# A change to a kernel

A Trainium2 kernel in raw Bass. Each change is traced through the code before it is run; then its result is given, and at the end why.

## The inputs

From the reference program:

~~~python
D_MODEL = 1024
BATCH = 1
SEQ = 128
DEPTH = 1
DEC_BATCH = 1
DEC_SEQ = 1024
PAST_LEN = 128
GRID_W = 64
CHUNK = 128
EPS = 1e-6
SSD_HEADS = 8
SSD_HEADDIM = 64
SSD_WIDTH = SSD_HEADS * SSD_HEADDIM
SSD_GROUPS = 2
SSD_STATE = 128
SSD_CONV = 5
XBC_DIM = SSD_WIDTH + 2 * SSD_GROUPS * SSD_STATE
RET_HEADS = 8
RET_KDIM = 64
RET_VDIM = 64
RET_QK_WIDTH = RET_HEADS * RET_KDIM
RET_V_WIDTH = RET_HEADS * RET_VDIM
ROPE_BASE = 10000.0
MIX_WIDTH = SSD_WIDTH + RET_V_WIDTH
PROJ_WIDTH = SSD_WIDTH + XBC_DIM + 2 * SSD_HEADS + 2 * RET_QK_WIDTH + 2 * RET_V_WIDTH
PEER_HEADS = 8
PEER_NKEYS = 128
PEER_EXPERTS = PEER_NKEYS * PEER_NKEYS
PEER_QDIM = 256
PEER_HALF = PEER_QDIM // 2
PEER_TOPK = 16
PEER_BLOCK = 128
kernel_name = 'hybrid_ssd_retention_peer_diffusion_step'
~~~

The reference program's inputs, by name, type and shape:

~~~text
x_prompt: float32 [1, 128, 1024]
x_sample: float32 [1, 1024, 1024]
state_ssd_fwd: float32 [1, 1, 8, 64, 128]
state_ssd_bwd: float32 [1, 1, 8, 64, 128]
state_ret_fwd: float32 [1, 1, 8, 64, 64]
state_ret_bwd: float32 [1, 1, 8, 64, 64]
c: float32 [1, 1024]
c_ctx: float32 [1024]
w_mod: float32 [1, 1024, 6144]
b_mod: float32 [1, 6144]
ln1_w: float32 [1, 1024]
w_in: float32 [1, 1024, 3600]
conv_w: float32 [1, 5, 1024]
conv_b: float32 [1, 1024]
dt_bias_f: float32 [1, 8]
dt_bias_b: float32 [1, 8]
a_log_f: float32 [1, 8]
a_log_b: float32 [1, 8]
d_skip: float32 [1, 8]
ssm_norm_w: float32 [1, 512]
ret_logit_f: float32 [1, 8]
ret_logit_b: float32 [1, 8]
ret_gn_w: float32 [1, 512]
ret_gn_b: float32 [1, 512]
w_out: float32 [1, 1024, 1024]
ln2_w: float32 [1, 1024]
peer_wq: float32 [1, 1024, 2048]
peer_keys: float32 [1, 8, 2, 128, 128]
peer_u: float32 [1, 16384, 1024]
peer_v: float32 [1, 16384, 1024]
lnf_w: float32 [1024]
~~~

## The kernel

This version passes the check below. Parts that the changes do not touch are left out, as marked.

~~~python
from contextlib import ExitStack
import numpy as np
import concourse.bass as bass
from concourse import mybir
F32 = mybir.dt.float32
F32R = mybir.dt.float32r
U32 = mybir.dt.uint32
ALU = mybir.AluOpType
ACT = mybir.ActivationFunctionType
AXX = mybir.AxisListType.X
UPTO = 99
P = 128
D = 1024
KD = D // P
# ... lines 15 to 17 left out
DENSE = NT - GT
TE = DENSE * P
HEADS = 8
# ... lines 21 to 28 left out
NKEY = 128
TOPK = 16
NSEL = HEADS * TOPK
NEG = -1e30
LOW = -3.0e38
class Chain:
    def __init__(self, eng, sem):
        self.eng, self.sem, self.base, self.n, self.per = eng, sem, 0, 0, None
    def step(self, n):
# ... lines 38 to 40 left out
        if self.per is None:
# ... lines 42 to 226 left out
def project_in(nc, g):
# ... lines 228 to 233 left out
    with ExitStack() as ctx:
# ... lines 235 to 428 left out
        def _(dve):
            dve.sem_inc(pre_free, 2)
            dve.sem_inc(acc_free, 2)
            def rest_x(n, s):
                dve.wait_ge(wx_hi_ready, n + 1)
                dve.tensor_tensor(wx_lo[s][:], wx[s][:], f(wx_hi[s][:]), ALU.subtract).then_inc(wx_lo_ready, 1)
            def rest_t(j):
                dve.wait_ge(wt_hi_ready, j + 1)
                dve.tensor_tensor(wt_lo[j % 2][:], wt[j % 2][:], f(wt_hi[j % 2][:]), ALU.subtract).then_inc(wt_lo_ready, 1)
            for q in range(T // TG):
                cols = slice(q * TG, (q + 1) * TG)
                dve.wait_ge(h_hi_ready, q + 1)
                dve.tensor_tensor(g.hT_lo[:, :, cols], g.hT[:, :, cols], f(h_hi[:, :, cols]), ALU.subtract).then_inc(h_lo_ready, 1)
# ... lines 442 to 465 left out
            dve.tensor_tensor(wd_lo[:], wd[:], f(wd_hi[:]), ALU.subtract).then_inc(wd_lo_ready, 1)
# ... lines 467 to 489 left out
def decay_terms(nc, g):
    with ExitStack() as ctx:
# ... lines 492 to 533 left out
        def _(dve):
# ... lines 535 to 543 left out
            own.link(dve.tensor_scalar(c[:], w[:], 1.0, None, ALU.subtract))
# ... lines 545 to 561 left out
            own.link(dve.tensor_tensor(c[:], g.ps[2][:, 0:16 * NR].rearrange("p (r c) -> p r c", r=NR), cum[:], ALU.subtract))
# ... lines 563 to 594 left out
def backward_states(nc, g):
    with ExitStack() as ctx:
# ... lines 597 to 661 left out
        def _(dve):
# ... lines 663 to 665 left out
            def step(n, s, t, a, b):
# ... lines 667 to 677 left out
                own.link(dve.tensor_tensor(v4(out, 0), v4(rp[:], 0), v4(rt[:], 0), ALU.subtract))
# ... lines 679 to 717 left out
def forward_scan(nc, g):
    with ExitStack() as ctx:
# ... lines 720 to 839 left out
        def _(dve):
# ... lines 841 to 850 left out
            def step(n, s, seq, b):
# ... lines 852 to 892 left out
                link(dve.tensor_tensor(h8(r[:]), h8(r[:]), heads_bcast(mean[:]), ALU.subtract))
# ... lines 894 to 910 left out
                link(dve.tensor_tensor(r[:], r[:], gb[:], ALU.add))
                link(dve.tensor_tensor(ycat[:, W_:], r[:], gate[:, 1, :], ALU.mult))
                dve.sem_inc(ycat_ready, 1)
            def mix(n, s):
                dve.wait_ge(out_done, n + 1)
                gain = lambda q: g1[:, bass.ds((n + 7) // 8, 1), q * 512:(q + 1) * 512].rearrange("p o (k c) -> p (o k) c", c=P)
                for q in range(2):
                    dve.tensor_tensor(gained[:, 4 * q:4 * q + 4, :], g.ps[6 + q][:].rearrange("p (k c) -> p k c", c=P), gain(q), ALU.mult).then_inc(mixchain, 1)
                dve.wait_ge(mixchain, n * 3 + 2)
                dve.tensor_tensor(xt[s][:].rearrange("p (k c) -> p k c", c=P), xt[s][:].rearrange("p (k c) -> p k c", c=P), gained, ALU.add).then_inc(mixchain, 1)
                dve.wait_ge(mixchain, n * 3 + 3)
                dve.sem_inc(mixed, 1)
            steps(dve, step)
            mix(NT - 1, 0)
        @block.tensor
        def _(pe):
            pe.wait_ge(small, 7 * 16)
            def step(n, s, seq, b):
                first = isinstance(n, int)
                pe.wait_ge(loaded[s], (n // 2) * 80 + 80)
                if not first:
                    pe.wait_ge(state_ready, n)
                qk = W_ + 2 * P
                for gr in range(2):
                    mm = pe.matmul(g.ps[4][:, gr * P:(gr + 1) * P], bc[s][:, gr, :], bc[s][:, 2 + gr, :], start=True, stop=True)
                mm.then_inc(st_done, 1)
                for c in range(16):
                    mm = pe.transpose(g.ps[c // 4][0:HD, (c % 4) * P:(c % 4 + 1) * P], rec[s][:, qk + c * HD:qk + (c + 1) * HD], g.ident[:])
                mm.then_inc(qkT_done, 1)
                for q in range(4):
                    if q == 3:
                        pe.wait_ge(qkT_ready, n * 4 + 4)
                    segment(pe, g, q, g.ps[(5, 6, 7, 0)[q]], n).then_inc(seg_done, 1)
                for h in range(HEADS):
                    mm = pe.matmul(g.ps[1 + h // 4][:, (h % 4) * P:(h % 4 + 1) * P], qkT[:, 8 + h, :], qkT[:, h, :], start=True, stop=True)
                mm.then_inc(sr_done, 1)
                pe.wait_ge(dec_ready, n * 4 + 1)
                if not first:
                    project(n - 1)
                if not first:
                    pe.wait_ge(out_stored, 64)
                pe.wait_ge(zeroed, 1)
                for gr in range(2):
                    c = bc[s][:, 2 + gr, :]
                    cols = slice(gr * 256, (gr + 1) * 256)
                    pe.matmul(g.ps[3][:, cols], c, sf[:, cols], start=True, stop=True)
                    pe.matmul(g.ps[5][:, cols], c, g.SB[:, bass.ds(b, 1), cols].rearrange("p o c -> p (o c)"), start=True, stop=True)
                pe.wait_ge(M_ready, n + 1)
                if not first:
                    pe.wait_ge(mixed, n + 2)
                for h in range(HEADS):
                    cols = slice(h * HD, (h + 1) * HD)
                    mm = pe.matmul(g.ps[6][:, cols], M[:, h, :], rec[s][:, cols], start=True, stop=True)
                mm.then_inc(ssd_done, 1)
                pe.wait_ge(weighed, n * 3 + 3)
                for h in range(HEADS):
                    pe.matmul(g.ps[(7, 0)[h // 4]][:, (h % 4) * P:(h % 4 + 1) * P], qkT[:, h, :],
                              sr[:, h].rearrange("p f d -> p (f d)"), start=True, stop=True)
                pe.wait_ge(Mr_ready, n + 1)
                for h in range(HEADS):
                    cols = slice(h * HD, (h + 1) * HD)
                    mm = pe.matmul(g.ps[4][:, cols], Mr[:, h, :], zvg[s][:, W_ + h * HD:W_ + (h + 1) * HD], start=True, stop=True)
                mm.then_inc(ret_done, 1)
                for gr in range(2):
                    cols = slice(gr * 256, (gr + 1) * 256)
                    pe.matmul(g.ps[1][:, cols], rec[s][:, W_ + gr * P:W_ + (gr + 1) * P], xw[:, cols], start=True, stop=True)
                for h in range(HEADS):
                    cols = slice(h * HD, (h + 1) * HD)
                    k = rec[s][:, qk + W_ + h * HD:qk + W_ + (h + 1) * HD]
                    mm = pe.matmul(g.ps[2][0:HD, cols], k, vw[:, cols], start=True, stop=True)
                mm.then_inc(new_states, 1)
            def project(n):
                pe.wait_ge(ycat_ready, n + 1)
                for k in range(KD):
                    mm = pe.transpose(g.ps[(3, 5)[k // 4]][:, (k % 4) * P:(k % 4 + 1) * P], ycat[:, k * P:(k + 1) * P], g.ident[:])
                mm.then_inc(yT_done, 1)
                pe.wait_ge(yT_ready, n + 1)
                for q in range(2):
                    for k in range(KD):
                        mm = pe.matmul(g.ps[6 + q][:], yT[:, k, :], wo[:, k, q * 512:(q + 1) * 512], start=(k == 0), stop=(k == KD - 1))
# ... lines 991 to 997 stand in the diff
            z = dve.max(best_of(i)[:, 8 * r:8 * r + 8], values(i))
        link(z)
        dve.memset(pad[:], 0.0)
        for i in range(lists):
            z = dve.max_index(place_of(i)[:, 8 * r:8 * r + 8], best_of(i)[:, 8 * r:8 * r + 8], values(i))
        link(z)
        if r == 0:
            dve.memset(pad[:], 0.0)
# ... lines 1006 to 1011 stand in the diff
    f = lambda ap: ap.bitcast(F32)
    with ExitStack() as ctx:
        sb = lambda n, s, d=F32: ctx.enter_context(nc.sbuf_tensor(n, s, d))
        sems = []
        sem = lambda n: new_sem(nc, ctx, f"sl_{n}", sems)
        hg_hi, hg_lo = sb("hg_hi", [P, KD, GT * P], F32R), sb("hg_lo", [P, KD, GT * P], F32R)
        w, w_lo = zip(*(twin(nc, ctx, f"wq{i}", [P, KD, P]) for i in range(2)))
        w_hi = [sb(f"wq_hi{i}", [P, KD, P], F32R) for i in range(2)]
        pad = sb("slpad", [P, 1])
        qT = [g.big[:, 4608 + i * T:4608 + (i + 1) * T] for i in range(2)]
        sc = [g.big[:, 4608 + (2 + i) * T:4608 + (3 + i) * T] for i in range(2)]
        keys = g.big[:, 4608 + 4 * T:4608 + 4 * T + NL * NKEY].rearrange("p (h c) -> p h c", h=NL)
        keys_in, w_loaded = sem("keys"), [sem("w0"), sem("w1")]
        h_hi_ready, h_lo_ready, w_hi_ready, w_lo_ready = sem("hhi"), sem("hlo"), sem("whi"), sem("wlo")
        q_done, q_copied, s_done, s_copied, searched = sem("q"), sem("qc"), sem("s"), sem("sc"), sem("searched")
        turned, rows_copied, chain = sem("turned"), sem("rows"), sem("chain")
        ctx.callback(clear_sems, nc, sems)
        block = ctx.enter_context(nc.Block())
        halves = lambda j: (g.hT[:, j, 0:GT * P], g.hT[:, j, GT * P:T])
        @block.sync
        def _(sp):
            for j in range(2):
                sp.dma_start(w[j][:], g.wq_blocks[j]).then_inc(w_loaded[j], 16)
            sp.dma_start(keys, g.keys_T).then_inc(keys_in, 16)
            for j in range(2, NL):
                sp.wait_ge(q_done, 3 * (j - 1))
                sp.dma_start(w[j % 2][:], g.wq_blocks[j]).then_inc(w_loaded[j % 2], 16)
        @block.scalar
        def _(act):
            def split_w(j):
                act.wait_ge(w_loaded[j % 2], 16 * (j // 2 + 1))
                act.activation(w_hi[j % 2][:], w[j % 2][:], ACT.Copy).then_inc(w_hi_ready, 1)
            def copy_scores(j):
                for m in range(3):
                    act.wait_ge(s_done, 3 * j + m + 1)
                    if m == 0 and j >= 2:
                        act.wait_ge(searched, j - 1)
                    act.activation(sc[j % 2][:, m * 3 * P:(m + 1) * 3 * P], g.ps[6 + (3 * j + m) % 2][:, 0:3 * P], ACT.Copy).then_inc(s_copied, 1)
            split_w(0)
            for k in range(KD):
                few, many = halves(k)
                act.activation(hg_hi[:, k, :], few, ACT.Copy)
                act.activation(g.h_hi[:, k, :], many, ACT.Copy).then_inc(h_hi_ready, 1)
            split_w(1)
            for j in range(NL):
                for c, (a, b) in enumerate(CH):
                    act.wait_ge(q_done, 3 * j + c + 1)
                    if c == 0 and j >= 2:
                        act.wait_ge(s_done, 3 * (j - 1))
                    act.activation(qT[j % 2][:, a:b], g.ps[3 * (j % 2) + c][:, 0:b - a], ACT.Copy).then_inc(q_copied, 1)
                if j >= 1:
                    copy_scores(j - 1)
                if j + 2 < NL:
                    split_w(j + 2)
            copy_scores(NL - 1)
            for q in range(GT):
                for i in range(2):
                    act.wait_ge(turned, 2 * q + i + 1)
                    act.activation(g.hrow[:, q, i * 512:(i + 1) * 512], g.ps[2 * q + i][:], ACT.Copy).then_inc(rows_copied, 1)
        @block.gpsimd
        def _(pool):
            for j in range(NL):
                pool.wait_ge(w_hi_ready, j + 1)
                pool.tensor_tensor(w_lo[j % 2][:], w[j % 2][:], f(w_hi[j % 2][:]), ALU.subtract).then_inc(w_lo_ready, 1)
        @block.vector
        def _(dve):
            own = Chain(dve, chain)
            for k in range(KD):
                few, many = halves(k)
                dve.wait_ge(h_hi_ready, k + 1)
                dve.tensor_tensor(hg_lo[:, k, :], few, f(hg_hi[:, k, :]), ALU.subtract)
                dve.tensor_tensor(g.h_lo[:, k, :], many, f(g.h_hi[:, k, :]), ALU.subtract).then_inc(h_lo_ready, 1)
            for j in range(NL):
                dve.wait_ge(s_copied, 3 * j + 3)
                top_rounds(dve, own.link, pad, lambda t: sc[j % 2][:, t * P:(t + 1) * P], lambda t: g.best[:, t, j, :],
                           lambda t: g.place[:, t, j * TOPK:(j + 1) * TOPK], NT)
                dve.sem_inc(searched, 1)
        @block.tensor
        def _(pe):
            def query(j):
# ... lines 1092 to 1126 left out
NE = NKEY
H1, BODY = 48, 8
H2 = H1 + DENSE * BODY
# ... lines 1130 to 1139 left out
def hidden_and_gates(nc, g):
# ... lines 1141 to 1143 left out
    with ExitStack() as ctx:
# ... lines 1145 to 1149 left out
        uw, u_hi, u_lo = pair("uw", [P, KD, P]), pair("u_hi", [P, KD, P], F32R), pair("u_lo", [P, KD, P], F32R)
        so = pair("so", [P, HALF])
        sel3, iota, pad = sb("sel3", [P, 3, TE]), sb("iota", [P, P]), sb("hgpad", [P, 1])
        cand = g.big[:, 4608:6656].rearrange("p (h a b) -> p h a b", h=HEADS, a=TOPK)
        hit = g.big[:, 6656:8704].rearrange("p (s a) -> p s a", a=TOPK)
        placef = g.big[:, 8704:8960].rearrange("p (h s k) -> p h s k", s=2, k=TOPK)
# ... lines 1156 to 1158 left out
        pos = g.big[:, 9600:9728].bitcast(U32)
# ... lines 1160 to 1167 left out
        u_hi_ready, u_lo_ready, s_done, act_done = sem("uhi"), sem("ulo"), sem("s"), sem("act")
# ... lines 1169 to 1172 left out
        i16 = iota[:, 0:TOPK].unsqueeze(1).broadcast_to([P, NSEL, TOPK])
        spread = lambda s: placef[:, :, s, :].unsqueeze(2).broadcast_to([P, HEADS, TOPK, TOPK])
# ... lines 1175 to 1177 left out
        def _(sp):
            sp.dma_start(uw[0][:], g.u_T[0]).then_inc(u_loaded[0], 16)
            sp.dma_start(uw[1][:], g.u_T[1]).then_inc(u_loaded[1], 16)
            sp.dma_start(iota[:], g.iota_d).then_inc(small, 16)
            sp.sem_inc(so_stored[0], 16)
            sp.sem_inc(so_stored[1], 16)
            def store(e, b):
                sp.wait_ge(act_done, e * 2 + b + 1)
                sp.dma_start(g.s_d[bass.ds(e, 1), :, b * HALF:(b + 1) * HALF].rearrange("o p t -> p (o t)"), so[b][:]).then_inc(so_stored[b], 16)
            def load(e, s):
                sp.wait_ge(u_lo_ready, e - 1)
                sp.dma_start(uw[s][:], g.u_T[bass.ds(e, 1)].rearrange("o p k c -> p (o k) c")).then_inc(u_loaded[s], 16)
            load(2, 0)
            load(3, 1)
            with sp.Fori(0, NE // 2 - 2) as j:
                for s in range(2):
                    for b in range(2):
                        store(j * 2 + s, b)
                    load(j * 2 + (s + 4), s)
            for e in range(NE - 4, NE):
                for b in range(2):
                    store(e, b)
            for b in range(2):
                sp.wait_ge(so_stored[b], 16 * (NE + 1))
        @block.scalar
        def _(act):
            def split_u(e, s, j):
                act.wait_ge(u_loaded[s], j * 16 + 16)
                act.activation(u_hi[s][:], uw[s][:], ACT.Copy).then_inc(u_hi_ready, 1)
            def gelu(e, s):
                for b in range(2):
                    act.wait_ge(s_done, e * 2 + b + 1)
                    act.wait_ge(so_stored[b], e * 16 + 16)
                    act.activation(so[b][:], g.ps[4 + 2 * s + b][:, 0:HALF], ACT.Gelu_apprx_tanh).then_inc(act_done, 1)
            def plain(e, s, j):
                gelu(e, s)
                split_u(e + 2, s, j + 1)
            split_u(0, 0, 0)
            split_u(1, 1, 0)
            act.sem_inc(copied, 2 * R)
            act.sem_inc(g_stored, 16)
            plain(0, 0, 0)
            plain(1, 1, 0)
            with act.Fori(1, H1 // 2 - 1) as j:
                plain(j * 2, 0, j)
                plain(j * 2 + 1, 1, j)
            act.wait_ge(top_ready, 1)
            act.activation(topv, topv, ACT.Exp).then_inc(exp_done, 1)
            plain(H1 - 2, 0, H1 // 2 - 1)
            plain(H1 - 1, 1, H1 // 2 - 1)
            for d in range(DENSE):
                act.wait_ge(turned, d + 1)
                act.activation(sel3[:, :, d * P:(d + 1) * P], g.ps[d % 4][:, 0:3 * P].rearrange("p (c t) -> p c t", c=3),
                               ACT.Copy).then_inc(sel_copied, 1)
            def evacuate(d, i, q):
                r = d * PER + 4 * i + q
                if i == 0 and q == 0:
                    act.wait_ge(g_stored, d * 16 + 16)
                for b in range(2):
                    act.wait_ge(prod, r * 2 + b + 1)
                    t = (4 * i + q) * G + b * (G // 2)
                    act.activation(out[:, :, t:t + G // 2].rearrange("p c t -> p t c"),
                                   g.ps[2 * (q % 2) + b][:].rearrange("p (t c) -> p t c", c=P), ACT.Copy).then_inc(copied, 1)
            with act.Fori(0, DENSE) as d:
                for k in range(BODY):
                    e, s = d * BODY + (H1 + k), k % 2
                    j = d * (BODY // 2) + (H1 + k) // 2
                    if k < 4:
                        for q in range(4):
                            evacuate(d, k, q)
                    plain(e, s, j)
                    if k == 3:
                        act.wait_ge(copied, d * (2 * PER) + 2 * PER + 2 * R)
                        act.dma_start(g.gates_d.rearrange("b a t -> a b t")[:, :, bass.ds(d * P, P)], out).then_inc(g_stored, 16)
            plain(H2, 0, H2 // 2)
            plain(H2 + 1, 1, H2 // 2)
            act.wait_ge(dots_done, GT * NSEL)
            act.activation(g.dots, g.dots, ACT.Gelu_apprx_tanh).then_inc(gelu_done, 1)
            with act.Fori(H2 // 2 + 1, NE // 2 - 1) as j:
                plain(j * 2, 0, j)
                plain(j * 2 + 1, 1, j)
            gelu(NE - 2, 0)
            gelu(NE - 1, 1)
            act.wait_ge(g_stored, 16 * (DENSE + 1))
        @block.gpsimd
# ... lines 1263 to 1273 stand in the diff
                if e < H1:
                    turn = slots_between(U1, 8, H1 - 3, e)
                else:
                    turn = range(min(u_slot(e), GT * NSEL), min(u_slot(e + 1), GT * NSEL))
                for n in turn:
                    if n >= NU:
                        pool.wait_ge(dots_done, n - NU + 1)
                    gather(n, g.u_rows, n // NSEL, n % NSEL)
                if e == H2 + 3:
                    pool.wait_ge(dots_done, GT * NSEL)
                for n in slots_between(V1, H2 + 3, NE - 1, e):
# ... lines 1285 to 1296 stand in the diff
                z.then_inc(dots_done, 1)
            def dots(n, many):
                for i in range(n, min(n + many, GT * NSEL)):
                    dot(i)
                return n + many
            def choose(t, n, many):
                dve.tensor_copy(placef.rearrange("p h s k -> p (h s) k"), g.place[:, t])
# ... lines 1304 to 1312 stand in the diff
                link(dve.tensor_scalar(ab[:, 1], pos, 15, None, ALU.bitwise_and))
                link(dve.tensor_copy(abf, ab))
                h4 = hit.rearrange("p (h k) a -> p h k a", h=HEADS)
                for s in range(2):
# ... lines 1317 to 1325 stand in the diff
                if t == GT - 1:
                    for q in range(GT):
                        link(dve.tensor_scalar(first[:, q], idx[:, q, 0], float(NKEY), None, ALU.mult))
                        link(dve.tensor_tensor(g.pick[q], first[:, q], idx[:, q, 1], ALU.add))
# ... lines 1330 to 1335 stand in the diff
            link(dve.reciprocal(den, den))
            link(dve.tensor_tensor(every, every, den.unsqueeze(2).broadcast_to([P, NT * HEADS, TOPK]), ALU.mult))
            for q in range(GT):
                z = dve.tensor_copy(g.gate01[q], topv[:, q])
            link(z)
            dve.sem_inc(sel_ready, 1)
            dve.wait_ge(sel_copied, DENSE)
            numbers = iota[:].unsqueeze(1).broadcast_to([P, G, P])
            def group(r):
                s = r % R
                if r >= R:
                    dve.wait_ge(prod, 2 * (r - R) + 2)
                for q in range(G):
                    t = r * G + q
                    dve.tensor_scalar(one[s][:, q], iota[:], sel3[:, 0, t:t + 1], sel3[:, 2, t:t + 1], ALU.is_equal, ALU.mult)
                dve.tensor_tensor(two[s], numbers, sel3[:, 1, r * G:(r + 1) * G].unsqueeze(2).broadcast_to([P, G, P]),
                                  ALU.is_equal).then_inc(pair_ready, 1)
            for d in range(DENSE):
                for k in range(BODY):
# ... lines 1355 to 1365 stand in the diff
                    z = dve.tensor_scalar(g.hrow[:, q], rows[n % NU], g.coef[:, q, i:i + 1], None, ALU.mult)
                else:
                    dve.wait_ge(added, n - 1)
                    z = dve.scalar_tensor_tensor(g.hrow[:, q], rows[n % NU], g.coef[:, q, i:i + 1], g.hrow[:, q], ALU.mult, ALU.add)
                z.then_inc(added, 1)
        @block.tensor
        def _(pe):
            def half(e, s, b, first=False):
                if b == 0:
                    pe.wait_ge(u_lo_ready, e + 1)
                if not first:
                    pe.wait_ge(act_done, e * 2 + (b - 3))
                for k in range(KD):
                    for i, (u, h) in enumerate(((u_hi, g.h_hi), (u_hi, g.h_lo), (u_lo, g.h_hi))):
                        mm = pe.matmul(g.ps[4 + 2 * s + b][:, 0:HALF], u[s][:, k, :], h[:, k, b * HALF:(b + 1) * HALF],
                                       start=(k == 0 and i == 0), stop=(k == KD - 1 and i == 2))
                mm.then_inc(s_done, 1)
            def hidden(e, s, first=False):
                half(e, s, 0, first)
                half(e, s, 1, first)
            def product(d, i, q):
                r = d * PER + 4 * i + q
                pe.wait_ge(pair_ready, r + 1)
                for b in range(2):
                    pe.wait_ge(copied, r * 2 + b + 1)
                    for c in range(G // 2):
                        mm = pe.matmul(g.ps[2 * (q % 2) + b][:, c * P:(c + 1) * P], one[q % R][:, b * (G // 2) + c], two[q % R][:, b * (G // 2) + c],
                                       start=True, stop=True)
                    mm.then_inc(prod, 1)
            hidden(0, 0, True)
            hidden(1, 1, True)
            with pe.Fori(1, H1 // 2) as j:
                hidden(j * 2, 0)
                hidden(j * 2 + 1, 1)
            pe.wait_ge(sel_ready, 1)
            for d in range(DENSE):
                if d >= 4:
                    pe.wait_ge(sel_copied, d - 3)
                for c, x in enumerate((idx[:, GT + d, 0], idx[:, GT + d, 1], topv[:, GT + d])):
                    mm = pe.transpose(g.ps[d % 4][:, c * P:(c + 1) * P], x, g.ident[:])
                mm.then_inc(turned, 1)
            pe.wait_ge(sel_copied, DENSE)
            with pe.Fori(0, DENSE) as d:
                for k in range(BODY):
                    e, s = d * BODY + (H1 + k), k % 2
                    for b in range(2):
                        if k < 4:
                            product(d, k, 2 * b)
                            product(d, k, 2 * b + 1)
                        half(e, s, b)
            with pe.Fori(H2 // 2, NE // 2) as j:
                hidden(j * 2, 0)
                hidden(j * 2 + 1, 1)
VA, VB = 104, GT * NSEL - V1 - 104
def outputs(nc, g):
    RING, TA, TB = 4, 4, DENSE - 4
    N = 2 * NE
    f = lambda ap: ap.bitcast(F32)
    with ExitStack() as ctx:
        sb = lambda n, s, d=F32: ctx.enter_context(nc.sbuf_tensor(n, s, d))
        sems = []
        sem = lambda n: new_sem(nc, ctx, f"ou_{n}", sems)
        psem = lambda n, k=RING: [sem(f"{n}{i}") for i in range(k)]
        vw, v_lo = zip(*(twin(nc, ctx, f"vw{i}", [P, D]) for i in range(RING)))
        a, a_lo = zip(*(twin(nc, ctx, f"ga{i}", [P, TA * P]) for i in range(RING)))
        v_hi, a_hi = ([sb(f"{n}{i}", [P, w], F32R) for i in range(RING)] for n, w in (("v_hi", D), ("a_hi", TA * P)))
        gt = [sb(f"gt{i}", [P, TA * P]) for i in range(RING)]
        ya, x = sb("ya", [P, TA, D]), sb("fnx", [P, NT, D])
        g2, lnf, junk, ss = sb("g2", [P, 2, D]), sb("lnfw", [P, D]), sb("fnjunk", [P, D]), sb("fnss", [P, NT])
        rows = [g.hT[:, 4 + i, 0:D] for i in range(NU)]
        v_loaded, a_loaded, row_loaded = psem("vl"), psem("al"), psem("row", NU)
        v_hi_ready, v_lo_ready, a_ready, a_hi_ready, a_lo_ready, o_done = (
            sem(n) for n in ("vhi", "vlo", "a", "ahi", "alo", "o"))
        added, ya_done, small, ms_ready, root_done, chain, fin, stored = (
            sem(n) for n in ("added", "ya", "small", "ms", "root", "chain", "fin", "st"))
        ctx.callback(clear_sems, nc, sems)
        block = ctx.enter_context(nc.Block())
        span = lambda p: (0, TA * P) if p == 0 else (TA * P, TE)
        @block.sync
        def _(sp):
            def loads(p, e, j):
                c0, c1 = span(p)
                for s in range(RING):
                    sp.wait_ge(o_done, p * NE + e + (s + 1))
# ... lines 1450 to 1453 left out
            for p in range(2):
                with sp.Fori(0, NE // RING) as j:
# ... lines 1456 to 1462 left out
        def _(act):
            def ready(p, e, j, which):
                c0, c1 = span(p)
                for s in which:
                    act.wait_ge(v_loaded[s], j * 16 + (p * NE // RING + 1) * 16)
                    act.activation(v_hi[s][:], vw[s][:], ACT.Copy).then_inc(v_hi_ready, 1)
                    act.wait_ge(a_ready, p * NE + e + (s + 1))
                    act.activation(a_hi[s][:, 0:c1 - c0], a[s][:, 0:c1 - c0], ACT.Copy).then_inc(a_hi_ready, 1)
            with act.Fori(0, NE // RING // 2) as j:
# ... lines 1472 to 1475 left out
            with act.Fori(NE // RING // 2, NE // RING) as j:
                ready(0, j * RING, j, range(RING))
            ready(1, 0, 0, range(RING - 1))
            act.wait_ge(o_done, RING + NE)
# ... lines 1480 to 1482 left out
            with act.Fori(1, NE // RING - 2) as j:
# ... lines 1484 to 1486 left out
            with act.Fori(NE // RING - 2, NE // RING) as j:
# ... lines 1488 to 1498 left out
        def _(dve):
# ... lines 1500 to 1507 left out
            def gated(p, e):
                c0, c1 = span(p)
                n, s = p * NE + e, e % RING
# ... lines 1511 to 1513 left out
                dve.tensor_tensor(v_lo[s][:], vw[s][:], f(v_hi[s][:]), ALU.subtract).then_inc(v_lo_ready, 1)
                dve.wait_ge(a_hi_ready, n + 1)
                dve.tensor_tensor(a_lo[s][:, 0:c1 - c0], a[s][:, 0:c1 - c0], f(a_hi[s][:, 0:c1 - c0]), ALU.subtract).then_inc(a_lo_ready, 1)
# ... lines 1517 to 1523 left out
            for e in range(NE):
                gated(0, e)
                for n in slots_between(VA, 0, NE, e):
                    add_row(n)
            dve.wait_ge(small, 64)
            for e in range(NE):
# ... lines 1530 to 1563 left out
        def _(pe):
            pe.sem_inc(o_done, RING)
            def products(p, e, first=False, last=False):
                for s in range(RING):
                    pe.wait_ge(v_lo_ready, p * NE + e + (s + 1))
                    pe.wait_ge(a_lo_ready, p * NE + e + (s + 1))
# ... lines 1570 to 1579 left out
            for p in range(2):
                products(p, 0, True)
                with pe.Fori(1, NE // RING - 1) as j:
                    products(p, j * RING)
                products(p, NE - RING, last=True)
# ... lines 1585 to 1620 left out
def rope_tables():
# ... lines 1622 to 1626 left out
    for half, pos in enumerate((t // 64, t % 64)):
        ang = (pos.astype(np.float32)[:, None] * inv[None, :]).astype(np.float32)
# ... lines 1629 to 1696 left out
~~~

## The check

Each version is built for the chip and then run in the instruction-level simulator with its race detector on. The run must end, and the outputs must be finite and agree with the reference within bounds. A version can fail by a data race, a semaphore race, a deadlock, NaN or inf, wrong values, a read of memory that it has not written, or a refusal by the build. The simulator fills memory that was never written with NaN and refuses most reads of bytes that still belong to an earlier tile. The race detector takes semaphore waits and drains, with what follows from them, as order. Queue order serves between TensorE's matmuls and transposes, except in the row-tile case below; on another engine it does not order a compute instruction's write after an earlier compute instruction's read, whatever the distance. It also counts as data races, when nothing orders them, two engines on one PSUM bank and 32-partition quadrant, reads included; two matmuls from different row tiles of one tiling mode into one bank and quadrant; and two Pool instructions in which different Q7 cores both read or both write the same 16 partitions, the cores being counted from each operand's start partition. A wait on an engine's compute instruction covers its earlier compute instructions. Most reads of SBUF or PSUM bytes last written under another tensor's name are refused, padding included.

## Change 1, to the kernel above

~~~diff
--- before.py
+++ after.py
@@ -991,7 +991,7 @@
                 mm.then_inc(out_done, 1)
             steps(pe, step)
             project(NT - 1)
-def top_rounds(dve, link, pad, values, best_of, place_of, lists):
+def top_rounds(dve, link, pad, values, best_of, place_of, lists, between=None):
     for r in range(2):
         dve.memset(pad[:], 0.0)
         for i in range(lists):
@@ -1006,6 +1006,8 @@
             for i in range(lists):
                 z = dve.match_replace(values(i), best_of(i)[:, 0:8], values(i), LOW)
             link(z)
+            if between is not None:
+                between()
 NL = 2 * HEADS
 def score_lists(nc, g):
     CH = ((0, GT * P), (GT * P, GT * P + TE // 2), (GT * P + TE // 2, T))
@@ -1263,11 +1265,6 @@
         def _(pool):
             def gather(n, table, q, i):
                 pool.indirect_dma_start(rows[n % NU], None, table, bass.IndirectOffsetOnAxis(ap=g.pick[q][:, i:i + 1], axis=0)).then_inc(row_loaded[n % NU], 16)
-            def low(e):
-                pool.wait_ge(u_hi_ready, e + 1)
-                pool.tensor_tensor(u_lo[e % 2][:], uw[e % 2][:], f(u_hi[e % 2][:]), ALU.subtract).then_inc(u_lo_ready, 1)
-            low(0)
-            low(1)
             for e in range(NE):
                 if e == 8:
                     pool.wait_ge(picked, 1)
@@ -1285,12 +1282,15 @@
                     if n >= NU:
                         pool.wait_ge(added, n - NU + 1)
                     gather(n, g.v_rows, n % 2, n // 2)
-                if e + 2 < NE:
-                    low(e + 2)
         @block.vector
         def _(dve):
             own = Chain(dve, chain)
             link = own.link
+            blocks = iter(range(NE))
+            def low():
+                e = next(blocks)
+                dve.wait_ge(u_hi_ready, e + 1)
+                dve.tensor_tensor(u_lo[e % 2][:], uw[e % 2][:], f(u_hi[e % 2][:]), ALU.subtract).then_inc(u_lo_ready, 1)
             def dot(n):
                 dve.wait_ge(row_loaded[n % NU], 16 * (n // NU + 1))
                 z = dve.tensor_tensor_reduce(rows[n % NU], rows[n % NU], g.hrow[:, n // NSEL], 1.0, 0.0, ALU.mult, ALU.add, g.dots[:, n // NSEL, n % NSEL:n % NSEL + 1])
@@ -1304,9 +1304,11 @@
                 b4 = g.best[:, t].rearrange("p (h s) k -> p h s k", s=2)
                 link(dve.tensor_tensor(cand, b4[:, :, 0, :].unsqueeze(3).broadcast_to([P, HEADS, TOPK, TOPK]),
                                        b4[:, :, 1, :].unsqueeze(2).broadcast_to([P, HEADS, TOPK, TOPK]), ALU.add))
+                low()
                 n = dots(n, many // 4)
                 top_rounds(dve, link, pad, lambda i: cand[:, i].rearrange("p a b -> p (a b)"), lambda i: top[:, i, :],
-                           lambda i: pos[:, i * TOPK:(i + 1) * TOPK], HEADS)
+                           lambda i: pos[:, i * TOPK:(i + 1) * TOPK], HEADS, low)
+                low()
                 n = dots(n, many - 3 * (many // 4))
                 dve.tensor_tensor(topv[:, t].rearrange("p (h k) -> p h k", h=HEADS), top, top[:, :, 0:1].broadcast_to([P, HEADS, TOPK]), ALU.subtract)
                 dve.tensor_scalar(ab[:, 0], pos, 4, None, ALU.logical_shift_right)
@@ -1317,9 +1319,12 @@
                     link(dve.tensor_tensor(hit, abf[:, s].unsqueeze(2).broadcast_to([P, NSEL, TOPK]), i16, ALU.is_equal))
                     link(dve.tensor_tensor(h4, h4, spread(s), ALU.mult))
                     link(dve.tensor_reduce(idx[:, t, s], hit, AXX, ALU.add))
+                    low()
                     n = dots(n, many // 4)
                 return n
             dve.wait_ge(small, 16)
+            low()
+            low()
             n = 0
             for t in range(NT):
                 n = choose(t, n, 0 if t < GT else (9 if t < 6 else 8))
@@ -1330,6 +1335,7 @@
                     dve.sem_inc(picked, 1)
             assert n == U1
             dve.sem_inc(top_ready, 1)
+            low()
             dve.wait_ge(exp_done, 1)
             every = topv.rearrange("p t k -> p (t k)").rearrange("p (l k) -> p l k", k=TOPK)
             link(dve.tensor_reduce(den, every, AXX, ALU.add))
@@ -1355,11 +1361,15 @@
                     if k < 4:
                         for q in range(4):
                             group(d * PER + 4 * k + q)
+                    low()
                     n = dots(n, 3 if k < 4 else 4)
+            low()
             dve.wait_ge(gelu_done, 1)
             for q in range(GT):
                 link(dve.tensor_tensor(g.coef[:, q], g.dots[:, q], g.gate01[q], ALU.mult))
             for n in range(V1):
+                if n % 3 == 0 and H2 + 2 + n // 3 < NE:
+                    low()
                 q, i, m = n % 2, n // 2, GT * NSEL + n
                 dve.wait_ge(row_loaded[n % NU], 16 * (m // NU + 1))
                 if n < GT:
~~~

### Trace

1. The diff, in order.
- `top_rounds` gains `between=None`. It is called at 12 spaces, the depth of the `memset(pad)` under `if r == 0:`, so inside that branch.
- Pool loses `low(e)`: `low(0)`, `low(1)`, and `low(e + 2)` per trip. The buffers are `u_lo`, `uw`, `u_hi`; the semaphores are `u_hi_ready`, `u_lo_ready`.
- DVE gains `blocks = iter(range(NE))` and `low()`, which takes the next block number at each call.
- `choose` gains one `low()` after `cand`, `low` as `between`, one after `top_rounds`, and one per `s`.
- The main DVE stream gains two before the tiles, one after `top_ready`, one per `(d, k)`, one before `wait_ge(gelu_done, 1)`, and some in the `V1` loop.

2. Constants. The definitions of NT and GT are left out, but other lines fix them. `copy_scores` moves three pieces of `3 * P` into a `T`-wide `sc`, so T = 9·128 and NT = 9. `gather(n, g.v_rows, n % 2, n // 2)` and `if n < GT` fit GT = 2. Then DENSE = 7, TE = 896, H2 = 48 + 7·8 = 104, NE = 128. The dots agree: tiles 2..5 give 4·9 = 36, tiles 6..8 give 24, sum 60; the body gives 7·(4·3 + 4·4) = 196; 60 + 196 = 256 = GT·NSEL.

3. Operands of the new `low`. `dve.tensor_tensor(u_lo, uw, f(u_hi), ALU.subtract)` reads two SBUF tensors over all 128 partitions and writes an F32R tensor in SBUF. Both inputs start at partition 0, so the two-quadrant hang in the Trainium skill's VectorE page does not arise. `uw[s]` is written by the DMA that `u_loaded[s]` reports to ACT, and `u_hi[s]` by the ACT copy. DVE waits on `u_hi_ready`, which covers both. Legal and initialised.

4. Does the new writer of `u_lo[e % 2]` overtake PE reading block e−2? `low(e)` waits `u_hi_ready >= e + 1`. The increment comes from `split_u(e)` in `plain(e - 2)`, after `gelu(e - 2)` waited `s_done` up to 2(e−2)+2. PE is through with that block by then. `load(e)` waits `u_lo_ready >= e - 1`, so `uw` is replaced only after `low(e - 2)` ended, and ACT overwrites `u_hi` only after that load. Ordered both ways.

5. Does `between()` spoil the chain in `top_rounds`? It runs after `link(z)` on the match_replace and touches neither `values`, `best_of` nor `pad`. Its increment goes to `u_lo_ready`, not to `chain`. No conflict is visible; the body of `link` is left out.

6. Does Pool without `low` run too early? U gathers start at e = 8, after `picked`. For n >= NU they wait `dots_done >= n - NU + 1`. At e = H2 + 3 Pool waits `dots_done >= 256` before the first V gather, and later ones wait `added`. The pacing is held by these waits, so nothing is lost with `low`.

7. The block counter, by hand.
- Two calls before the tiles: e = 0, 1.
- Each `choose`: 1 after `cand`, 1 from `between` (round 0 only), 1 after `top_rounds`, 2 in the `s` loop, so 5. Nine tiles give 45: e = 2..46.
- One after `top_ready`: e = 47.
- Body, 7·8 = 56: e = 48..103.
- One after the body: e = 104.
So 105 calls precede `dve.wait_ge(gelu_done, 1)`, and `u_lo_ready` can reach 105 there.

8. The early waits with those numbers. `low(47)` needs `u_hi_ready >= 48`, from `split_u(47)` in `plain(45)`, the last trip (j = 22) of the first ACT loop, before `act.wait_ge(top_ready, 1)`. It is met, and `exp_done` follows. PE can run `hidden(46)` and `hidden(47)`, and ACT splits 48 and 49.

9. The body, first trip. DVE issues groups 0..3, then `low(48)`. With R = 2 (as the four PSUM banks and `q % 2` suggest; its definition is left out) group 2 needs `prod >= 2` and group 3 `prod >= 4`. PE does products 0 and 1 before `half(48, 0, 0)`, which waits `u_lo_ready >= 49`. So groups 2 and 3 go through, `low(48)` runs and PE continues. A middle trip, k = 2: `low(50)` needs `split_u(50)` from `plain(48)`, available since k = 0; products 8 and 9 again precede the half. The last trip, k = 7 of d = 6, gives e = 103 on DVE and on PE. No cycle here.

10. After the body, does anything ahead of `gelu_done` need block 105? ACT runs `plain(H2, 0, H2 // 2)`, then `plain(H2 + 1, 1, H2 // 2)`, then `act.wait_ge(dots_done, GT * NSEL)`, then the Gelu with `.then_inc(gelu_done, 1)`. `plain(105)` starts with `gelu(105, 1)`, which waits `s_done >= 105·2 + 1 = 211`. Increment 211 comes from PE's `half(105, 1, 0)`, which waits `u_lo_ready >= 106`. Step 7 leaves it at 105.

11. Can the 106th increment come from elsewhere? Only `low` increments `u_lo_ready`, and the Pool calls are gone. The next DVE call is `low()` at n = 0 of the `V1` loop, taking e = 105, but it stands behind `dve.wait_ge(gelu_done, 1)`. DVE waits for ACT, ACT for PE, PE for DVE. `split_u(105)` ran in `plain(103)`, so `u_hi_ready` is no obstacle; only the DVE position is.

12. The `V1` loop tells the same story. `H2 + 2 + n // 3 < NE` gives 106 + k < 128, at most 22 calls, and its 106 presumes that blocks 0..105 are done. The total would be 127, leaving block 127 without its low part.

13. Weighing. Operands, buffer reuse, `pad` and Pool's gathers close. The cycle between `gelu_done`, `s_done` 211 and `u_lo_ready` 106 depends on no timing: DVE has issued 105 low parts where ACT's order needs 106. The forecast is a hang just after the dense body.

Verdict before the run: it deadlocks (chance of passing: 3 in 100).

### Result

The version deadlocked.

~~~text
DeadlockException: Deadlock detected!
simulate(): machine quiescent with 7 timeline(s) still parked — deadlock:
  Core 0: PE waits for DVE, DVE waits for ACT, ACT waits for PE.
  The program has branches, so an instruction said to be still to come may never run.
  Core 0: PE is stuck at I-17936 (FusedRegOps, just before kernel.py:1390): hg_ulo (Sem105) is 105 and must be >= 106. DVE I-12351 (TensorTensor, kernel.py:1293) would add 1, but comes 3 instructions after I-12346, where DVE is stuck; 21 more instructions would add to it.
  Core 0: DVE is stuck at I-12346 (TensorTensor, kernel.py:1369): hg_gelu (Sem169) is 0 and must be >= 1. ACT I-8434 (Activation, kernel.py:1257) would add 1, but comes 5 instructions after I-8426, where ACT is stuck.
  Core 0: ACT is stuck at I-8426 (EventSemaphore, just before kernel.py:1213): hg_s (Sem104) is 210 and must be >= 211. PE I-13712 (Matmult, kernel.py:1390) adds 1 on each pass of its loop, and PE is stuck in that loop at I-17936; 3 more instructions would add to it.
  Core 0: PL is stuck at I-9539 (RegisterMove, just before kernel.py:1267): hg_added (Sem168) is 0 and must be >= 1. DVE I-12353 (TensorScalarPtr, kernel.py:1376) would add 1, but comes 4 instructions after I-12346, where DVE is stuck; 79 more instructions would add to it.
  Core 0: SP is stuck at I-17855 (FusedRegOps, just before kernel.py:1191): hg_ulo (Sem105) is 105 and must be >= 106. DVE I-12351 (TensorTensor, kernel.py:1293) would add 1, but comes 3 instructions after I-12346, where DVE is stuck; 21 more instructions would add to it.
~~~

## Trying a fix

Steps 7 and 10 to 12 found this: `hg_ulo` is 105 where PE needs 106, `hg_s` is 210 where ACT needs 211, and `hg_gelu` stays 0. Block 105 needs a `low()` ahead of `gelu_done`; placed there, it also fits the `V1` loop's count.

~~~diff
--- before.py
+++ after.py
@@ -1365,4 +1365,5 @@
                     n = dots(n, 3 if k < 4 else 4)
             low()
+            low()
             dve.wait_ge(gelu_done, 1)
             for q in range(GT):
~~~

`low(105)` needs `u_hi_ready` 106, which `split_u(105)` in `plain(103)` supplies before ACT waits on `dots_done`. PE then reaches `s_done` 211 and 212. The loop's 22 calls, the one named plus 21 more, take blocks 106 to 127, 128 in all, so the iterator does not run out. Blocks 106 and 107 are split before the Gelu. The remaining risk is a race that the hang hid in the `V1` loop or later; no such race is visible. Chance of passing: 90 in 100.

The patched version passed the check.

The run confirms that 106 calls ahead of `dve.wait_ge(gelu_done, 1)` close the cycle and that 128 calls fit the blocks; it was not run on a chip. The patch cures the fault and keeps the whole change, with DVE held for block 105's split before that wait. By the code, a second `low()` after `dve.sem_inc(top_ready, 1)` would also serve; that was not run.

## Why change 1 failed

The rule comes from the code: `half(e, s, 0)` waits `u_lo_ready >= e + 1`, so DVE may not wait for ACT's Gelu before it has made the low part of each block that ACT passes first. The old Pool code made `low(105)` in its trip e = 103, ahead of the waits of later trips. By the code a chip would hang too, since semaphore waits alone make the cycle; not run.

The trace in hindsight. The forecast of a hang was right. Steps 7, 10 and 11 decided it and hold: 105 low parts ahead of the wait, a 106th needed, and no other source for it. Step 2 inferred NT and GT from left-out definitions; the reported count agrees with the two together. Step 9 guessed R = 2; that the run got past the body leaves no cycle there. Step 5 left the body of `link` open, and the patched version passed with it unchanged. Step 12's 22 calls agree with the one named instruction plus "21 more". Its missing block 127 is the same missing call, and the extra `low()` of the patched version supplies it.

To carry over. When per-block work moves onto an engine that also waits for a later stage, count the blocks issued ahead of each such wait and compare that with the last block the awaited stage consumes before it signals.
